# A change to a kernel

A Trainium2 kernel in raw Bass. Each change is traced through the code before it is run; then its result is given, and at the end why.

## The inputs

From the reference program:

~~~python
D_MODEL = 1024
BATCH = 1
SEQ = 256
DEPTH = 2
N_MIXERS = 2
N_SELF_HEADS = 12
N_MEM_HEADS = 4
HEAD_DIM = 64
SELF_WIDTH = N_SELF_HEADS * HEAD_DIM
MEM_WIDTH = N_MEM_HEADS * HEAD_DIM
MIX_WIDTH = SELF_WIDTH + MEM_WIDTH
N_MEM = 256
D_FF = -(-8 * D_MODEL // (3 * 256)) * 256
FOX_Q_BLOCK = 128
MOBA_BLOCK = 256
MOBA_TOPK = 3
MOBA_Q_CHUNK = 32
N_FOX_LAYERS = (DEPTH + 1) // 2
N_MOBA_LAYERS = DEPTH // 2
FOX_PROJ = 3 * SELF_WIDTH + N_SELF_HEADS + MEM_WIDTH
MOBA_PROJ = 3 * SELF_WIDTH + MEM_WIDTH
NEG = -1e30
RMS_EPS = 1e-6
DEPTH_2 = 1
CHUNK = 64
Q_BLOCK = 128
EPS = 1e-6
MLA_HEADS = 8
QK_NOPE = 64
QK_ROPE = 32
QK_HEAD = QK_NOPE + QK_ROPE
V_HEAD = 64
Q_LORA = 256
KV_LORA = 128
ROPE_THETA = 10000.0
LRU_WIDTH = 1024
LRU_BLOCKS = 8
LRU_BW = LRU_WIDTH // LRU_BLOCKS
CONV_WIDTH = 4
LRU_C = 8.0
PEER_HEADS = 8
N_KEYS = 128
N_EXPERTS = N_KEYS * N_KEYS
PEER_DKEY = 256
PEER_HALF = PEER_DKEY // 2
PEER_TOPK = 16
TOKEN_BLOCK = 128
_drawn_inputs = setup_inputs
def setup_inputs(seed=0):
    out = dict(first_inputs(seed))
    for name, value in second_inputs(seed + 1).items():
        if name != "x":
            out[name + "_2"] = value
    return out
def setup_inputs(seed=0):
    import zlib
    import numpy as np
    out = dict(_drawn_inputs(seed))
    spreads = {}
    factors = {'norm_mix': 3.374,
     'norm_mem': 8.0,
     'b_ada_2': 2.693,
     'norm1_g_2': 8.0,
     'q_a_norm_g_2': 8.0,
     'kv_a_norm_g_2': 8.0,
     'q_norm_g_2': 8.0,
     'k_norm_g_2': 8.0,
     'conv_b_2': 5.206,
     'b_rg_2': 30.474,
     'b_ig_2': 21.498,
     'norm2_g_2': 44.634}
    for name, (base, spread) in spreads.items():
        noise = np.random.default_rng([zlib.crc32(name.encode()), seed]).standard_normal(out[name].shape)
        drawn = base * np.exp(spread * noise) if base else spread * noise
        out[name] = __import__('jax').numpy.asarray(drawn.astype(out[name].dtype))
    for name, factor in factors.items():
        out[name] = (out[name] * factor).astype(out[name].dtype)
    return out
~~~

## The kernel

This version passes the check below. Parts that the changes do not touch are left out, as marked.

~~~python
from contextlib import ExitStack
import numpy as np
import concourse.bass as bass
from concourse import mybir
P = 128
T = 256
NB = T // P
D = 1024
KC = D // P
FF = 2816
NF = FF // P
HEADS = 12
ITEMS = 32
DH = 64
QKH = 96
# ... lines 16 to 18 left out
RING = 6
# ... lines 20 to 36 left out
EPS = 1e-6
# ... lines 38 to 41 left out
I32 = mybir.dt.int32
ALU = mybir.AluOpType
# ... lines 44 to 49 stand in the diff
         ("q", 3, 1), ("k", 3, 1), ("q", 4, 1), ("k", 4, 1), ("v", 4, 0), ("v", 5, 0),
         ("q", 5, 1), ("k", 5, 1), ("wo", 0, 1), ("wo", 1, 1)) + tuple(("wo", c, 0) for c in range(2, KC))
# ... lines 52 to 56 left out
NORM_BANK = 3
# ... lines 58 to 60 left out
PROJ_UNITS = [33, 32]
LAYER_AT = [0, PROJ_UNITS[0] + 3 * NF]
FUSED_AT = [LAYER_AT[0] + 5, LAYER_AT[1] + 4]
def stream_order():
    order = []
    for layer in range(2):
        at, gate = LAYER_AT[layer], 1 - layer
# ... lines 68 to 91 left out
    steps, at = [], 0
# ... lines 93 to 109 left out
N_UNITS = SPLIT_UNITS + 16
SIDE = 10
# ... lines 112 to 118 stand in the diff
SCORES_FROM = QUERIES_FROM + 3
FINAL_TAKEN = SCORES_FROM + 8 * 3 + 4 + 2
COLS = {}
_at = 0
for _name, _n in (("norm_mix0", 8), ("norm_mix1", 8), ("norm_mem0", 8), ("norm_mem1", 8), ("norm_ffn0", 8),
# ... lines 124 to 129 left out
CONST = {}
# ... lines 131 to 136 left out
def two_blocks(nc, wstream, x_t, mem_t, cols, const, head_gains, c_rows, positions, w_krope, w_uq, w_ukv,
               w_rg, w_ig, sub_keys, w_ada, expert_u, expert_v, out):
    with ExitStack() as ctx:
        def sb(name, shape, dt=F32):
            return ctx.enter_context(nc.sbuf_tensor(name, shape, dt))
# ... lines 142 to 144 left out
        def sem(name):
            return ctx.enter_context(nc.semaphore(name))
        ring = sb("ring", [P, RING * D])
        X = sb("X", [P, KC, T])
        X2L, = beneath("x2_lo", [P, 1, KC, T])
        XN = sb("XN", [P, KC, T])
# ... lines 151 to 153 left out
        MEM = sb("MEM", [P, KC, T])
        RECH, = beneath("rec_hi", [P, 1, KC, T])
        SQ = sb("SQ", [P, KC, T])
# ... lines 157 to 159 left out
        MEML, MEMH = beneath("mem_split", [P, 2, KC, T])
# ... lines 161 to 164 left out
        QT = attn[:, 0:2048].rearrange("p (c t) -> p c t", c=KC)
        KT = attn[:, 4096:6144].rearrange("p (c t) -> p c t", c=KC)
        V = attn[:, 6144:8192].rearrange("p (b e) -> p b e", b=NB)
# ... lines 168 to 174 left out
        MN = late[:, 6144:8192].rearrange("p (c t) -> p c t", c=KC)
        XC = MN
        XH, XL = beneath("x_split", [P, 2, KC, T])
        mid = sb("mid", [P, 8 * 259 + 4 * 768])
        LX = mid[:, 0:8 * 259].rearrange("p (c t) -> p c t", c=KC)
# ... lines 180 to 186 left out
        SC = soft[:, 4 * T:8 * T].rearrange("p (s t) -> p s t", s=4)
        PR = soft[:, 8 * T:12 * T].rearrange("p (s t) -> p s t", s=4)
# ... lines 189 to 213 left out
        RS = sb("RS", [P, T])
        RM = sb("RM", [P, T])
# ... lines 216 to 221 stand in the diff
        nmax = sb("nmax", [P, 8])
        ssum = sb("ssum", [P, 8])
        rsum = sb("rsum", [P, 8])
        FY, FG, FT, FQ = (mid[:, a * T:(a + 1) * T] for a in range(16, 20))
# ... lines 226 to 228 left out
        DG = soft[:, 0:2 * T]
# ... lines 230 to 239 left out
        S = mid[:, 0:4096]
# ... lines 241 to 271 left out
        ones = con[:, CONST["ones"]:CONST["ones"] + T]
# ... lines 273 to 277 left out
        def colv(name, c=0):
            return col[:, COLS[name] + c:COLS[name] + c + 1]
        PS = ctx.enter_context(nc.psum_tensor("PS", [P, 8, 512], F32))
        H2N = [PS[:, 4 + 2 * b:6 + 2 * b, :].rearrange("p a e -> p (a e)") for b in range(NB)]
        unit_landed = [sem(f"unit_landed{s}") for s in range(RING)]
# ... lines 283 to 285 left out
        mh_ready, ml_ready = sem("mh_ready"), sem("ml_ready")
        xh_ready, xl_ready = sem("xh_ready"), sem("xl_ready")
# ... lines 288 to 293 stand in the diff
        ada_landed = [sem(f"ada_landed{s}") for s in range(ADA_SLOTS)]
        ada_used = sem("ada_used")
        x_updated = sem("x_updated")
        tile_for = {"act": sem("tile_for_act"), "vec": sem("tile_for_vec"), "res": sem("tile_for_residual"),
                    "std": sem("sum_for_std")}
        took = {"act": sem("act_took"), "vec": sem("vec_took"), "res": x_updated, "std": sem("std_ready")}
        residual_squared, summed = sem("residual_squared"), sem("summed")
        squared, normed, mem_normed = sem("squared"), sem("normed"), sem("mem_normed")
        vec_step, act_step = sem("vec_step"), sem("act_step")
# ... lines 303 to 344 left out
            def due(s, k=1):
                awaited[s.name] = awaited.get(s.name, 0) + k
                return awaited[s.name]
            def one(s, k=1):
                made[s.name] = made.get(s.name, 0) + k
                return 1
            def own(s):
                return made[s.name]
# ... lines 353 to 363 left out
        def hi_of(u):
            return split_of(u)[:, 0:D]
        def lo_of(u):
            return split_of(u)[:, D:2 * D]
# ... lines 368 to 416 left out
        def _(sp):
            order = stream_order()
            def unit_rows(a, i=None):
                if i is None:
                    return wstream[a // DMAU][:, (a % DMAU) * D:(a % DMAU + 1) * D]
                return wstream[bass.ds(i * (RING // DMAU) + a // DMAU, 1)].rearrange("o p e -> (o p) e")[
                    :, (a % DMAU) * D:(a % DMAU + 1) * D]
            def load(u, a, i=None):
# ... lines 425 to 432 stand in the diff
                    if u == RING:
# ... lines 434 to 437 left out
                at += PROJ_UNITS[layer]
# ... lines 439 to 549 left out
        def _(pe):
            due, one, own = counts()
            free = {}
            made = {"act": 0, "vec": 0, "res": 0, "std": 0}
            unit = [0]
            def begin(bank):
                if bank in free:
                    pe.wait_ge(*free[bank])
            def handed(bank, by):
                made[by] += 1
                free[bank] = (took[by], made[by])
                return 1
# ... lines 562 to 567 left out
            def tile_T(bank, by, src, waits=None):
                begin(bank)
                w = next_unit()
                for k in range(KC):
                    if waits is not None:
                        pe.wait_ge(waits, due(waits))
                    mm = pe.matmul(PS[:, bank, 0:T], w(k), src[:, k, :], start=(k == 0), stop=(k == KC - 1))
# ... lines 575 to 581 stand in the diff
                        pe.wait_ge(hi_waits, due(hi_waits))
# ... lines 583 to 596 stand in the diff
                    if hi_waits is not None:
                        pe.wait_ge(hi_waits, due(hi_waits))
                        pe.wait_ge(lo_waits, due(lo_waits))
                    mm = pe.matmul(PS[:, bank, :].rearrange("p (s t) -> p s t", s=2), hi_of(u)[:, k * P:(k + 1) * P],
# ... lines 601 to 603 left out
                pe.wait_ge(units_begun, u + 1 if i is None else i * RING + (u + 1))
                for k in range(KC):
# ... lines 606 to 615 stand in the diff
                xh, xl = x
                pe.wait_ge(hi_ready, u + 1)
                pe.wait_ge(units_begun, u + 1)
                for b in range(NB):
                    for q in range(4):
                        k = 4 * half + q
                        whi, wlo = (w[:, q * T:(q + 1) * T] for w in (hi_of(u), lo_of(u)))
# ... lines 623 to 628 left out
                if half:
                    mm.then_inc(tile_for["act"], handed(bank, "act"))
            def norm_sum(bank, src, chunks, k=None, units=ones[:, 0:P]):
                begin(bank)
                for c in range(chunks):
                    if k is None:
# ... lines 635 to 644 stand in the diff
                    pe.matmul(PS[:, bank, 0:T], ident, ones, start=True, stop=True)
            def transpose_tile(bank, by, parts):
                begin(bank)
                for q, (src, m, n) in enumerate(parts):
                    mm = pe.transpose(PS[0:n, bank, q * P:q * P + m], src, ident[0:m, 0:m])
                mm.then_inc(tile_for[by], handed(bank, by))
            def group_scores(layer, g):
# ... lines 652 to 658 stand in the diff
                    if layer < 2 and g - 1 < MEM_GROUPS:
                        pe.wait_ge(exp_done, base + g)
# ... lines 661 to 663 left out
                rows = [slice(DH * hh, DH * hh + DH) if layer < 2 else slice(0, QKH) for hh in range(2)]
# ... lines 665 to 718 left out
            pair_taken = {}
            def first_block(layer):
                at, base = LAYER_AT[layer], group_base[layer]
# ... lines 722 to 739 stand in the diff
                    pe.wait_ge(const_loaded, 16)
                for s, (kind, c, _) in enumerate(FUSED[:-KC]):
                    u = FUSED_AT[layer] + s
# ... lines 743 to 758 stand in the diff
                        for b in range(NB):
                            mm = pe.transpose(PS[:, FQ_BANK, b * P:(b + 1) * P], FT[:, b * P:(b + 1) * P], ident)
                        mm.then_inc(tile_for["vec"], handed(FQ_BANK, "vec"))
# ... lines 762 to 788 left out
            def feed_forward(layer):
                base = NF * layer
                def early_gate_up(f, par, u):
                    for which, done in enumerate((gate_ready, up_ready)):
                        bank = ff_bank(layer, which, par)
                        begin(bank)
                        ready = (xh_ready, xl_ready) if f == 0 and which == 0 else (None, None)
# ... lines 796 to 846 left out
                made["res"] += KC
            pe.wait_ge(blank_set, 1)
            def start_busy(times):
                for _ in range(times):
# ... lines 851 to 859 stand in the diff
                feed_forward(layer)
            bank = banks[2]
            def pair_part(c):
                s = odd_squared if c % 2 else squared
                pe.wait_ge(s, due(s))
                for b in range(NB):
                    mm = pe.matmul(PS[:, 3, 2 * b:2 * b + 2], SQ[:, c, b * P:(b + 1) * P], two_sums[:, c, :],
# ... lines 867 to 951 left out
            for c in range(KC):
# ... lines 953 to 957 left out
                mm.then_inc(tile_for["act"], handed(at, "act"))
            before, earlier = None, None
            for c in range(16):
                proj(bank["merge", c], MERGE_AT + c, x2)
                if c < 4:
                    pe.wait_ge(qk_normed, due(qk_normed))
                    for g in range(2):
# ... lines 965 to 971 stand in the diff
                before, earlier = now, before
            pe.wait_ge(heads_lo, group_base[2] + len(groups[2]))
            for j in range(4):
                u = WA_AT + j
                for o in range(2):
                    at = bank["wa", 2 * j + o]
                    begin(at)
# ... lines 979 to 987 left out
                    mm.then_inc(tile_for["vec"], handed(at, "vec"))
            for c in range(KC):
                at, u = bank["wl", c], WL_AT + c
                begin(at)
                mm = split_T(PS[:, at, 0:T], u, None, RECH, RECL, *((rech_ready, recl_ready) if c == 0 else (None, None)))
                mm.then_inc(tile_for["vec"], handed(at, "vec"))
            for c in range(KC):
                at, u = bank["wo", c], WO2_AT + c
                begin(at)
# ... lines 997 to 1003 stand in the diff
                    for q in range(2):
# ... lines 1005 to 1007 left out
                mm.then_inc(tile_for["act"], handed(bank, "act"))
# ... lines 1009 to 1105 left out
            for k in range(EXPK):
# ... lines 1107 to 1113 left out
                if k in GATE_AT:
# ... lines 1115 to 1117 left out
                    mm = pe.matmul(PS[:, 4 + g, :], ones[:, 0:P], DGATE[:, g * 512:(g + 1) * 512], start=True, stop=True)
                    mm.then_inc(tile_for["act"], handed(4 + g, "act"))
# ... lines 1120 to 1122 left out
        @block.scalar
        def _(act):
# ... lines 1125 to 1130 stand in the diff
                for c in range(chunks):
                    if updated is not None:
                        act.wait_ge(updated, due(updated))
                    act.activation(dst[:, c, :], src[:, c, :], ACT.Square).then_inc(squared, 1)
            def early_table(func):
                act.activation(spare[:, 0:1], col[:, 0:1], func)
            def std(bank, width, dst=RS):
                act.wait_ge(tile_for["std"], due(tile_for["std"]))
                act.activation(dst[:], PS[:, bank, 0:T], ACT.Sqrt, bias=EPS, scale=1.0 / width).then_inc(took["std"], 1)
            def split_hi(u, i=None):
                if u >= SPLIT_UNITS:
                    return
                v = 16 * (u // RING + 1)
                act.wait_ge(unit_landed[u % RING], v if i is None else i * 16 + v)
                if u >= SPLITS and not fills_wait(u):
                    act.wait_ge(split_begun, u - 1 if i is None else i * RING + (u - 1))
                act.activation(hi_of(u), raw(u), ACT.Copy).then_inc(hi_ready, 1)
            def chunks_hi(dst, src, s, done, chunks=range(KC)):
                for c in chunks:
                    act.wait_ge(s, due(s))
                    act.activation(dst[:, c, :], src[:, c, :], ACT.Copy).then_inc(done, 1)
            def take(dst, src, func=ACT.Copy, **kw):
                act.wait_ge(tile_for["act"], due(tile_for["act"]))
                act.activation(dst, src, func, **kw).then_inc(took["act"], one(took["act"]))
            def group_exps(layer, g):
# ... lines 1156 to 1160 left out
                src, dst = score_banks(nk) if pair >= 6 else two(SC, g, nk), two(PR, g, nk)
# ... lines 1162 to 1166 left out
            def group_turned(layer, g):
# ... lines 1168 to 1172 left out
                act.activation(two(PT, g, nk), halves(6, nk), ACT.Copy).then_inc(pt_copied, 1)
            def group_heads(layer, g):
                pair, b = groups[layer][g]
# ... lines 1176 to 1182 stand in the diff
                act.wait_ge(lam_ready, 1)
                act.activation(spl[:, 1, :], spl[:, 0, :], ACT.Exp, scale=-1.0).then_inc(act_step, one(act_step))
                act.wait_ge(act_step, own(act_step))
                act.activation(FG[:], FG[:], ACT.Ln, bias=1.0).then_inc(fgate_logs, 1)
                act.activation(spl[:, 1, :], spl[:, 1, :], ACT.Ln, bias=1.0).then_inc(sp_ln, 1)
            def first_block(layer):
                at, bank = LAYER_AT[layer], banks[layer]
                def tile(kind, c):
# ... lines 1191 to 1213 stand in the diff
                        group_exps(layer, before)
                    if earlier is not None:
                        group_turned(layer, earlier)
                    if earliest is not None:
                        group_heads(layer, earliest)
# ... lines 1219 to 1225 stand in the diff
                    elif kind == "k":
                        take(KT[:, c, :], tile("k", c))
                    elif c % 2:
                        take(V[:, :, (c // 2) * T:(c // 2 + 1) * T], value_tile("v", c))
# ... lines 1230 to 1253 left out
            def feed_forward(layer):
# ... lines 1255 to 1294 left out
                for f in (NF - 2, NF - 1):
                    split_hi(u)
                    silu(f, f % 2)
                    if layer == 0:
                        half = KC // 2 * (f % 2)
                        chunks_hi(MEMH, MN, mem_normed, mh_ready, range(half, half + KC // 2))
                    product_hi(f, f % 2, True)
                    split_hi(u + 1)
                    split_hi(u + 2)
# ... lines 1304 to 1321 stand in the diff
            act.wait_ge(gsf_set, 1)
            for c in range(KC):
                act.wait_ge(x_updated, due(x_updated))
                act.activation(XGH[:, c, 0:T], X[:, c, :], ACT.Copy, scale=gsf[:, c:c + 1]).then_inc(xh_ready, 1)
                if c % 2 == 0:
                    act.activation(SQ[:, c, :], X[:, c, :], ACT.Square).then_inc(squared, 1)
            early_table(ACT.Sqrt)
            act.wait_ge(pair_sums, 1)
            act.activation(roots[:, 0, :], PS[:, 3, 0:2 * NB].rearrange("p (b j) -> p b j", b=NB)[:, :, 0], ACT.Sqrt,
                           bias=EPS, scale=1.0 / D).then_inc(root, 1)
# ... lines 1332 to 1349 left out
            for c in range(KC):
                split_hi(LX_AT + c + 2)
                act.wait_ge(tile_for["act"], due(tile_for["act"]))
                act.activation(XC[:, c, :], PS[:, bank["lx", c], 0:T], ACT.Identity, scale=colv("conv_w", 24 + c),
                               bias=colv("conv_b", c))
# ... lines 1355 to 1491 left out
            for n in range(GROUPS):
                for k in range(EXPK):
# ... lines 1494 to 1502 left out
                    if n == 8 and k - 1 in GATE_AT:
                        g = GATE_AT.index(k - 1)
                        take(G2[:, g * 512:(g + 1) * 512], PS[:, 4 + g, :])
# ... lines 1506 to 1509 left out
        @block.vector
# ... lines 1511 to 1526 stand in the diff
                                                     ALU.mult, ALU.mult).then_inc(done, one(done))
            def split_lo(u, i=None):
                if u >= SPLIT_UNITS:
                    return
                ve.wait_ge(hi_ready, u + 1 if i is None else i * RING + (u + 1))
                ve.tensor_tensor(lo_of(u), raw(u), hi_of(u).bitcast(F32), ALU.subtract).then_inc(units_begun, 1)
            def chunks_lo(dst, src, hi, ready, done, chunks=range(KC)):
                for c in chunks:
                    ve.wait_ge(ready, due(ready))
                    ve.tensor_tensor(dst[:, c, :], src[:, c, :], hi[:, c, :].bitcast(F32),
                                     ALU.subtract).then_inc(done, one(done))
            def gain(name):
                return col[:, COLS[name]:COLS[name] + 8]
            def group_tops(layer, g):
# ... lines 1541 to 1546 left out
                if pair < 6:
                    for hh in range(2):
                        h = 2 * pair + hh
                        if layer == 2:
                            ins = ve.scalar_tensor_tensor(scores[:, hh, :], src[:, hh, :], hs8[:, b, h:h + 1], chunked[:, T - nk:T],
                                                          ALU.mult, ALU.add)
                        elif layer == 0:
                            ins = ve.scalar_tensor_tensor(scores[:, hh, :], src[:, hh, :], FQ[:, b * P + h:b * P + h + 1],
                                                          causal[:, T - nk:T], ALU.add, ALU.add)
                        else:
                            ins = ve.scalar_tensor_tensor(scores[:, hh, :], dist[:, T - nk:T], slopes[h], src[:, hh, :],
# ... lines 1558 to 1563 left out
            def group_normalise(layer, g):
# ... lines 1565 to 1571 left out
                for hh in range(2):
                    ins = ve.tensor_scalar(probs[:, hh, :], probs[:, hh, :], rsum[:, a + hh:a + hh + 1], None, ALU.mult)
                ins.then_inc(p_ready, 1)
            def group_low(layer, g):
                pair, b = groups[layer][g]
                ve.wait_ge(heads_ready, group_base[layer] + g + 1)
                ve.tensor_tensor(low_heads(layer, pair)[:, b * P:(b + 1) * P], PS[:, 7, 0:P],
# ... lines 1579 to 1593 stand in the diff
                    if layer == 0 and s == 0:
# ... lines 1595 to 1597 left out
                        ve.scalar_tensor_tensor(spl[:, 0, :], spl[:, 4, :], 2.0, lam, ALU.mult, ALU.add).then_inc(vec_step, one(vec_step))
# ... lines 1599 to 1613 left out
                    if layer == 0 and (kind, c) == ("v", 1):
                        ve.wait_ge(tile_for["vec"], due(tile_for["vec"]))
                        ve.tensor_copy(FQ[:], PS[:, FQ_BANK, 0:T]).then_inc(took["vec"], one(took["vec"]))
                        ve.wait_ge(took["vec"], own(took["vec"]))
# ... lines 1618 to 1620 left out
                        split_lo(FUSED_AT[layer] + s + 1)
                    if before is not None:
# ... lines 1623 to 1628 stand in the diff
                            scale_norm(MN, MEM, gain("norm_mem1"), RM, mem_normed, range(2 * q, 2 * q + 2))
                        else:
# ... lines 1631 to 1677 left out
            def feed_forward(layer):
# ... lines 1679 to 1779 left out
                if layer:
                    ve.tensor_copy(XGH[:, :, T], mod[:, 0:8]).then_inc(vec_step, one(vec_step))
                    ve.wait_ge(vec_step, own(vec_step))
                    ve.tensor_tensor(XGH[:, :, T + 1], mod[:, 0:8], XGH[:, :, T].bitcast(F32), ALU.subtract).then_inc(shift2_set, 1)
                    ve.wait_ge(gsf_set, 1)
                for c in range(KC):
                    if c < KC - 2:
                        ve.wait_ge(down_part, (KC // 2 - 1) * layer + c // 2 + 1)
                    else:
# ... lines 1789 to 1799 stand in the diff
                    ve.tensor_copy(hs8[:, 0, 0:NB], pos_i[:, :]).then_inc(vec_step, one(vec_step))
# ... lines 1801 to 1804 left out
                ve.tensor_scalar(ang[:, 6 + b, q * 16:q * 16 + 16], ang[:, b, q * 16:q * 16 + 16],
                                      float(np.float32(1 / (2 * np.pi))), 0.25 * q, ALU.mult, ALU.add).then_inc(vec_step, one(vec_step))
# ... lines 1807 to 1817 left out
                for part in (p1, p2, p3):
                    dst = ang[:, 2 + b, q * 16:q * 16 + 16]
# ... lines 1820 to 1825 left out
                last = ve.tensor_scalar(dst, dst, float(np.nextafter(np.float32(np.pi), np.float32(0))),
# ... lines 1827 to 1847 left out
            def head_scale(s):
# ... lines 1849 to 1866 left out
                for dst, u, v in ((w[0], t1, cos), (w[1], t2, sin), (w[2], t1, sin), (w[3], t2, cos)):
                    ve.tensor_tensor(dst, u, v, ALU.mult).then_inc(vec_step, one(vec_step))
                    if dst is w[3]:
                        ve.wait_ge(vec_step, own(vec_step))
                ve.wait_ge(vec_step, own(vec_step))
                ve.tensor_tensor(t1, w[0], w[1], ALU.subtract).then_inc(vec_step, one(vec_step))
                ve.tensor_tensor(t2, w[2], w[3], ALU.add).then_inc(qk_normed, one(qk_normed))
# ... lines 1874 to 1889 stand in the diff
            bank = banks[2]
            def gained_lo(c):
                ve.wait_ge(xh_ready, due(xh_ready))
                ve.scalar_tensor_tensor(XGL[:, c, :], X[:, c, :], gsf[:, c:c + 1], XGH[:, c, 0:T].bitcast(F32),
                                        ALU.mult, ALU.subtract).then_inc(xl_ready, one(xl_ready))
# ... lines 1895 to 1897 left out
            ve.reciprocal(roots[:, 1, :], roots[:, 0, :]).then_inc(vec_step, one(vec_step))
# ... lines 1899 to 1910 left out
            for q, r in ((0, 5), (1, 1)):
                for b in range(NB):
                    ins = ve.tensor_scalar(DG[:, q * T + b * P:q * T + (b + 1) * P], ident, roots[:, r, b:b + 1], None, ALU.mult)
# ... lines 1914 to 1990 left out
                    ve.wait_ge(tile_for["vec"], due(tile_for["vec"]))
# ... lines 1992 to 2035 left out
                    ve.wait_ge(tile_for["vec"], due(tile_for["vec"]))
# ... lines 2037 to 2039 left out
                ve.wait_ge(tile_for["vec"], due(tile_for["vec"]))
# ... lines 2041 to 2264 left out
    units = []
    sw = HEADS * DH
    for layer in range(2):
# ... lines 2268 to 2278 left out
        gate, up = _tiles(n["w_gate_up"][layer][:, :FF]), _tiles(n["w_gate_up"][layer][:, FF:])
# ... lines 2280 to 2288 left out
    for pair in range(4):
        units += [wa[pair:pair + 1], wl[2 * pair:2 * pair + 2]]
    units += [_tiles(n["w_out_2"][0]), _tiles(n["w_query_2"][0])]
    units = np.concatenate(units)
    pad = N_UNITS - units.shape[0]
    if pad:
        units = np.concatenate([units, np.zeros((pad, P, D), units.dtype)])
# ... lines 2296 to 2348 left out
~~~

## The check

Each version is built for the chip and then run in the instruction-level simulator with its race detector on. The run must end, and the outputs must be finite and agree with the reference within bounds. A version can fail by a data race, a semaphore race, a deadlock, NaN or inf, wrong values, a read of memory that it has not written, or a refusal by the build. The simulator fills memory that was never written with NaN and refuses most reads of bytes that still belong to an earlier tile.

## Change 1, to the kernel above

~~~diff
--- before.py
+++ after.py
@@ -44,6 +44,7 @@
 ACT = mybir.ActivationFunctionType
 AXX = mybir.AxisListType.X
 LAYER_TILES = [21, 20]
+ACT_TILES = [6, 20]
 PAIRS = 4
 FUSED = (("qm", 0, 0), ("qm", 1, 1), ("q", 0, 1), ("k", 0, 1), ("v", 0, 1), ("v", 1, 0),
          ("q", 1, 1), ("k", 1, 1), ("q", 2, 1), ("k", 2, 1), ("v", 2, 0), ("v", 3, 0),
@@ -112,7 +113,7 @@
 N_UNITS += N_UNITS % DMAU
 GROUP_FROM = 4
 LATE_GROUPS = 5
-LX_TAKEN = sum(LAYER_TILES) + 3
+LX_TAKEN = sum(ACT_TILES) + 3
 LATENT_TAKEN = LX_TAKEN + KC + 1 + 8
 RGIG_TAKEN = LATENT_TAKEN + KC + KC
 QUERIES_FROM = RGIG_TAKEN + 16 + 4
@@ -216,6 +217,8 @@
         mod = sb("mod", [P, 48])
         adat = sb("adat", [P, ADA_SLOTS])
         spare = sb("spare", [P, 1])
+        first_row = sb("first_row", [P, 2])
+        token_scale = sb("token_scale", [P, 2, NB])
         blank = sb("blank", [P, P])
         gs1 = sb("gs1", [P, 8])
         gs2 = sb("gs2", [P, 8])
@@ -288,6 +291,7 @@
         fh_ready, fl_ready = sem("fh_ready"), sem("fl_ready")
         latent_loaded = sem("latent_loaded")
         blank_set, units_set = sem("blank_set"), sem("units_set")
+        row_set, scale_ready, fgate_ready = sem("row_set"), sem("scale_ready"), sem("fgate_ready")
         mem_landed = sem("mem_landed")
         cols_loaded, x_loaded, setup_loaded = sem("cols_loaded"), sem("x_loaded"), sem("setup_loaded")
         const_loaded = sem("const_loaded")
@@ -425,8 +429,8 @@
                 sp.dma_start(ring[:, (u % RING) * D:(u % RING + 1) * D], unit_rows(a, i)).then_inc(unit_landed[u % RING], 16)
             for layer in range(2):
                 at = LAYER_AT[layer]
-                for u in range(at, at + PROJ_UNITS[layer]):
-                    if u == 0:
+                for u in range(max(at, 1), at + PROJ_UNITS[layer]):
+                    if u == 1:
                         sp.wait_ge(mem_landed, 16)
                     if u == 2:
                         sp.wait_ge(x_loaded, 16)
@@ -575,7 +579,14 @@
                     if k == 0:
                         mm.then_inc(units_begun, 1)
                 mm.then_inc(tile_for[by], handed(bank, by))
-            def split_T(out, u, i, xh, xl, hi_waits=None, lo_waits=None):
+            def split_T(out, u, i, xh, xl, hi_waits=None, lo_waits=None, fine_first=False):
+                def fine_activations(last):
+                    for k in range(KC):
+                        if lo_waits is not None:
+                            pe.wait_ge(lo_waits, due(lo_waits))
+                        mm = pe.matmul(out, hi_of(u)[:, k * P:(k + 1) * P], xl[:, k, :], start=False,
+                                       stop=last and k == KC - 1)
+                    return mm
                 pe.wait_ge(hi_ready, u + 1 if i is None else i * RING + (u + 1))
                 for k in range(KC):
                     if hi_waits is not None:
@@ -583,14 +594,13 @@
                     mm = pe.matmul(out, hi_of(u)[:, k * P:(k + 1) * P], xh[:, k, :], start=(k == 0), stop=False)
                     if k == 0:
                         mm.then_inc(split_begun, 1)
+                if fine_first:
+                    fine_activations(False)
                 pe.wait_ge(units_begun, u + 1 if i is None else i * RING + (u + 1))
                 for k in range(KC):
-                    pe.matmul(out, lo_of(u)[:, k * P:(k + 1) * P], xh[:, k, :], start=False, stop=False)
-                for k in range(KC):
-                    if lo_waits is not None:
-                        pe.wait_ge(lo_waits, due(lo_waits))
-                    mm = pe.matmul(out, hi_of(u)[:, k * P:(k + 1) * P], xl[:, k, :], start=False, stop=(k == KC - 1))
-                return mm
+                    mm = pe.matmul(out, lo_of(u)[:, k * P:(k + 1) * P], xh[:, k, :], start=False,
+                                   stop=fine_first and k == KC - 1)
+                return mm if fine_first else fine_activations(True)
             def split_wide(bank, u, i, x, hi_waits=None, lo_waits=None):
                 pe.wait_ge(hi_ready, u + 1 if i is None else i * RING + (u + 1))
                 for k in range(KC):
@@ -606,10 +616,17 @@
                     mm = pe.matmul(PS[:, bank, 0:T], lo_of(u)[:, k * P:(k + 1) * P], x[:, 0, k, :], start=False,
                                    stop=(k == KC - 1), skip_group_check=True)
                 return mm
-            def proj(bank, u, x, waits=(None, None)):
+            def proj(bank, u, x, waits=(None, None), by="act", fine_first=False):
                 begin(bank)
-                mm = split_T(PS[:, bank, 0:T], u, None, x[0], x[1], *waits)
-                mm.then_inc(tile_for["act"], handed(bank, "act"))
+                mm = split_T(PS[:, bank, 0:T], u, None, x[0], x[1], *waits, fine_first=fine_first)
+                mm.then_inc(tile_for[by], handed(bank, by))
+            def scale_by_token(q, rs):
+                pe.wait_ge(scale_ready, q + 1)
+                for b in range(NB):
+                    at = T + 4 * q + 2 * b
+                    mm = pe.matmul(PS[:, 7, at:at + 2], rs[:, b * P:(b + 1) * P], first_row[:], start=True, stop=True)
+                made["act"] += 1
+                mm.then_inc(tile_for["act"], 1)
             def pair_half(bank, u, half, x):
                 if half == 0:
                     begin(bank)
@@ -635,10 +652,10 @@
                         pe.wait_ge(squared, due(squared))
                     mm = pe.matmul(PS[:, bank, 0:T], units, src[:, c, :], start=(c == 0), stop=(c == chunks - 1))
                 mm.then_inc(tile_for["std"], handed(bank, "std"))
-            def chunk_sum(bank):
+            def chunk_sum(bank, src=SQ, units=ones[:, 0:P]):
                 pe.wait_ge(summed, due(summed, KC - 1))
                 begin(bank)
-                pe.matmul(PS[:, bank, 0:T], ones[:, 0:P], SQ[:, 0, :], start=True, stop=True).then_inc(
+                pe.matmul(PS[:, bank, 0:T], units, src[:, 0, :], start=True, stop=True).then_inc(
                     tile_for["std"], handed(bank, "std"))
             def keep_busy(times, bank=6):
                 for _ in range(times):
@@ -652,7 +669,8 @@
                 pair, b = groups[layer][g]
                 nk, base = keys_of(pair, b), group_base[layer]
                 if g % 2 == 0:
-                    pe.wait_ge(took["act"], pair_taken[layer, pair])
+                    for by, count in pair_taken[layer, pair]:
+                        pe.wait_ge(took[by], count)
                 if layer == 2 and g == 4:
                     pe.wait_ge(took["vec"], late_taken)
                 if g >= 1:
@@ -722,18 +740,20 @@
                 bank = banks[layer]
                 mem, x = (MEMH, MEML), (XH, XL)
                 taken = {}
-                proj(bank["km", 0], at, mem, (mh_ready, ml_ready))
-                taken["km", 0] = made["act"]
+                scaled_by = "act" if layer else "vec"
+                proj(bank["km", 0], at, mem, (mh_ready, ml_ready), by=scaled_by, fine_first=layer == 0)
                 if layer:
-                    norm_sum(NORM_BANK, SQ, KC)
-                proj(bank["km", 1], at + 1, mem)
-                taken["km", 1] = made["act"]
+                    chunk_sum(NORM_BANK)
+                proj(bank["km", 1], at + 1, mem, by=scaled_by)
                 pair_half(bank["vm", 1], at + 2, 0, mem)
+                if layer == 0:
+                    chunk_sum(7, XN, start_units)
+                    scale_by_token(0, RM)
                 pair_half(bank["vm", 1], at + 3, 1, mem)
-                taken["vm", 0] = made["act"]
+                taken["vm", 1] = made["act"]
                 fresh = (xh_ready, xl_ready)
                 if layer == 0:
-                    proj(bank["gate", 0], at + 4, x, fresh)
+                    proj(bank["gate", 0], at + 4, x, fresh, by=scaled_by)
                     fresh = (None, None)
                 before, earlier = None, None
                 if layer == 0:
@@ -743,16 +763,16 @@
                     if kind == "v":
                         pair_half(bank["v", c | 1], u, c % 2, x)
                     else:
-                        proj(bank[kind, c], u, x, fresh)
+                        proj(bank[kind, c], u, x, fresh, by=scaled_by)
                         fresh = (None, None)
-                    taken[kind, c] = made["act"]
+                    taken[kind, c] = made["act" if kind == "v" else scaled_by]
+                    if kind == "qm":
+                        pair_taken[layer, 6 + c] = ((scaled_by, taken[kind, c]), ("act", taken["vm", 1]))
                     for p in range(6):
-                        if (kind, c) == ("k", p):
-                            pair_taken[layer, p] = taken["k", p]
-                        if (kind, c) == ("v", 2 * (p // 2) + 1) and p % 2 == 0:
-                            pair_taken[layer, p] = taken[kind, c]
-                    if kind == "qm":
-                        pair_taken[layer, 6 + c] = taken["qm", c]
+                        if (kind, c) == (("v", p + 1) if p % 2 == 0 else ("k", p)):
+                            pair_taken[layer, p] = ((scaled_by, taken["k", p]), ("act", taken["v", p | 1]))
+                    if layer == 0 and (kind, c) == ("qm", 1):
+                        scale_by_token(1, RS)
                     if layer == 0 and (kind, c) == ("v", 0):
                         pe.wait_ge(fcum_ready, due(fcum_ready))
                         begin(FQ_BANK)
@@ -851,9 +871,8 @@
                     pe.matmul(PS[:, 6, 0:P], blank[:], blank[:], start=True, stop=True)
             start_busy(STARTING)
             pe.wait_ge(units_set, 1)
-            norm_sum(0, SQ, KC, units=start_units)
-            start_busy(2)
-            norm_sum(3, XN, KC, units=start_units)
+            pe.wait_ge(row_set, 1)
+            norm_sum(3, SQ, KC, units=start_units)
             start_busy(4)
             for layer in range(2):
                 first_block(layer)
@@ -965,7 +984,7 @@
                         transpose_tile(bank["qk", 2 * c + g], ("act", "vec")[g],
                                        [(QKN[:, c, (4 * g + h) * QKH:(4 * g + h + 1) * QKH], P, QKH) for h in range(4)])
                     for pair in range(4):
-                        pair_taken[2, pair] = made["act"]
+                        pair_taken[2, pair] = (("act", made["act"]),)
                     late_taken = made["vec"]
                 now = c - LATE_GROUPS if LATE_GROUPS <= c < LATE_GROUPS + len(groups[2]) else None
                 attend(2, now, before, earlier)
@@ -997,7 +1016,7 @@
                 mm = split_T(PS[:, at, 0:T], u, None, YH, YL, *((yh_ready, yl_ready) if c == 0 else (None, None)))
                 mm.then_inc(tile_for["res"], handed(at, "res"))
             unit[0] = SPLIT_UNITS
-            due(normed, 5 * KC)
+            due(normed, 4 * KC)
             def key_scores(h, bank, blocks=range(NB)):
                 begin(bank)
                 for b in blocks:
@@ -1125,6 +1144,7 @@
             due, one, own = counts()
             act.dma_start(MEM[:], mem_t).then_inc(mem_landed, 16)
             act.dma_start(col[:], cols).then_inc(cols_loaded, 16)
+            act.dma_start(ring[:, 0:D], wstream[0][:, 0:D]).then_inc(unit_landed[0], 16)
             act.dma_start(X[:], x_t).then_inc(x_loaded, 16)
             act.wait_ge(blank_set, 1)
             def squares(src, chunks=KC, updated=None, dst=SQ):
@@ -1176,7 +1196,7 @@
                 act.wait_ge(pv_done, group_base[layer] + g + 1)
                 act.activation(HH[:, pair, b * P:(b + 1) * P], PS[:, 7, 0:P], ACT.Copy).then_inc(heads_ready, 1)
             def forget_gate():
-                act.wait_ge(took["act"], own(took["act"]))
+                act.wait_ge(fgate_ready, 1)
                 act.activation(FG[:], FY[:], ACT.Abs).then_inc(act_step, one(act_step))
                 act.wait_ge(act_step, own(act_step))
                 act.activation(FG[:], FG[:], ACT.Exp, scale=-1.0).then_inc(act_step, one(act_step))
@@ -1191,23 +1211,34 @@
                     return PS[:, bank[kind, c], 0:T]
                 def value_tile(kind, c):
                     return PS[:, bank[kind, c], :].rearrange("p (b e) -> p b e", b=NB)
-                split_hi(at + 2)
-                take(KT[:, 6, :], tile("km", 0))
-                if layer:
+                def take_values(cols, src, q):
+                    act.wait_ge(tile_for["act"], due(tile_for["act"]))
+                    for b in range(NB):
+                        ins = act.activation(V[:, b, cols], src[:, b, :], ACT.Copy, scale=token_scale[:, q, b:b + 1])
+                    ins.then_inc(took["act"], one(took["act"]))
+                def take_scale(q):
+                    at = T + 4 * q
+                    take(token_scale[:, q, :], PS[:, 7, at:at + 2 * NB].rearrange("p (b j) -> p b j", b=NB)[:, :, 0])
+                    act.wait_ge(took["act"], own(took["act"]))
+                if layer == 0:
+                    split_hi(at + 3)
+                    split_hi(at + 4)
+                    std(7, D)
+                    take_scale(0)
+                    split_hi(at + 5)
+                    take_values(slice(768, D), value_tile("vm", 1), 0)
+                    split_hi(at + 6)
+                else:
+                    split_hi(at + 2)
+                    take(KT[:, 6, :], tile("km", 0))
                     early_table(ACT.Sqrt)
                     std(3, D)
-                split_hi(at + 3)
-                if layer == 0:
+                    split_hi(at + 3)
+                    take(KT[:, 7, :], tile("km", 1))
+                    split_hi(at + 4)
                     chunks_hi(XH, XN, normed, xh_ready)
-                take(KT[:, 7, :], tile("km", 1))
-                split_hi(at + 4)
-                if layer:
-                    chunks_hi(XH, XN, normed, xh_ready)
-                take(V[:, :, 768:D], value_tile("vm", 1))
-                split_hi(at + 5)
-                if layer == 0:
-                    split_hi(at + 6)
-                    take(FY[:], tile("gate", 0), ACT.Identity, bias=colv("b_f"))
+                    take(V[:, :, 768:D], value_tile("vm", 1))
+                    split_hi(at + 5)
                 before, earlier, earliest = None, None, None
                 for s, (kind, c, _) in enumerate(FUSED[:-KC]):
                     if before is not None:
@@ -1219,7 +1250,12 @@
                     split_hi(FUSED_AT[layer] + s + 2)
                     if layer == 0 and s == 0:
                         forget_gate()
-                    if kind == "q":
+                    if layer == 0:
+                        if (kind, c) == ("qm", 1):
+                            take_scale(1)
+                        elif kind == "v" and c % 2:
+                            take_values(slice((c // 2) * T, (c // 2 + 1) * T), value_tile("v", c), 1)
+                    elif kind == "q":
                         take(QT[:, c, :], tile("q", c), scale=DH ** -0.5)
                     elif kind == "qm":
                         take(QT[:, 6 + c, :], tile("qm", c), scale=DH ** -0.5)
@@ -1304,18 +1340,23 @@
                     u += 3
             act.activation(spare[:, 0:1], blank[:, 0:1], ACT.Sqrt)
             act.wait_ge(mem_landed, 16)
-            squares(MEM)
-            std(0, D, RM)
+            act.wait_ge(cols_loaded, 16)
+            for c in range(KC):
+                act.activation(MEMH[:, c, :], MEM[:, c, :], ACT.Copy, scale=colv("norm_mem0", c)).then_inc(mh_ready, 1)
+            split_hi(0)
+            std(3, D, RM)
+            split_hi(1)
             act.wait_ge(x_loaded, 16)
-            squares(X, dst=XN)
-            split_hi(0)
-            std(3, D)
-            chunks_hi(MEMH, MN, mem_normed, mh_ready)
-            split_hi(1)
-            act.wait_ge(cols_loaded, 16)
+            for c in range(KC):
+                act.activation(XN[:, c, :], X[:, c, :], ACT.Square).then_inc(residual_squared, 1)
+            split_hi(2)
+            for c in range(KC):
+                act.activation(XH[:, c, :], X[:, c, :], ACT.Copy, scale=colv("norm_mix0", c)).then_inc(xh_ready, 1)
             for layer in range(2):
                 if layer:
-                    squares(X, updated=x_updated)
+                    for c in range(KC):
+                        act.wait_ge(x_updated, due(x_updated))
+                        act.activation(SQ[:, c, :], X[:, c, :], ACT.Square).then_inc(residual_squared, 1)
                 first_block(layer)
                 feed_forward(layer)
             bank = banks[2]
@@ -1511,16 +1552,21 @@
         def _(ve):
             due, one, own = counts()
             slopes = [2.0 ** (-8.0 * (h + 1) / HEADS) for h in range(HEADS)]
-            def invert_rms(dst=RS):
+            def invert_rms(dst=RS, done=vec_step):
                 ve.wait_ge(took["std"], due(took["std"]))
-                ve.reciprocal(dst[:], dst[:]).then_inc(vec_step, one(vec_step))
-                ve.wait_ge(vec_step, own(vec_step))
-            def add_square(c):
+                ve.reciprocal(dst[:], dst[:]).then_inc(done, one(done))
+                ve.wait_ge(done, own(done))
+            def add_square(c, t=SQ):
                 ve.wait_ge(residual_squared, due(residual_squared))
                 if c:
                     if c > 1:
                         ve.wait_ge(summed, own(summed))
-                    ve.tensor_tensor(SQ[:, 0, :], SQ[:, 0, :], SQ[:, c, :], ALU.add).then_inc(summed, one(summed))
+                    ve.tensor_tensor(t[:, 0, :], t[:, 0, :], t[:, c, :], ALU.add).then_inc(summed, one(summed))
+            def gained_parts(dst, src, name, hi, ready, done):
+                for c in range(KC):
+                    ve.wait_ge(ready, due(ready))
+                    ve.scalar_tensor_tensor(dst[:, c, :], src[:, c, :], colv(name, c), hi[:, c, :].bitcast(F32),
+                                            ALU.mult, ALU.subtract).then_inc(done, one(done))
             def scale_norm(dst, src, gain, rs, done, chunks=range(KC)):
                 for c in chunks:
                     ve.scalar_tensor_tensor(dst[:, c, :], src[:, c, :], gain[:, c:c + 1], rs[:],
@@ -1579,15 +1625,37 @@
                                  HH[:, pair, b * P:(b + 1) * P].bitcast(F32), ALU.subtract).then_inc(heads_lo, 1)
             def first_block(layer):
                 at, bank = LAYER_AT[layer], banks[layer]
+                def take_scaled(dst, tile, rs, scale=None):
+                    ve.wait_ge(tile_for["vec"], due(tile_for["vec"]))
+                    src = PS[:, bank[tile], 0:T]
+                    if scale is None:
+                        ins = ve.tensor_tensor(dst, src, rs[:], ALU.mult)
+                    else:
+                        ins = ve.scalar_tensor_tensor(dst, src, scale, rs[:], ALU.mult, ALU.mult)
+                    ins.then_inc(took["vec"], one(took["vec"]))
                 if layer:
                     split_lo(at + 2)
                     invert_rms()
                     scale_norm(XN, X, gain("norm_mix1"), RS, normed)
                     split_lo(at + 3)
-                chunks_lo(XL, XN, XH, xh_ready, xl_ready)
-                split_lo(at + 4)
-                split_lo(at + 5)
-                if layer == 0:
+                    chunks_lo(XL, XN, XH, xh_ready, xl_ready)
+                    split_lo(at + 4)
+                    split_lo(at + 5)
+                else:
+                    for c in range(KC):
+                        add_square(c, XN)
+                    split_lo(at + 2)
+                    invert_rms(RM, scale_ready)
+                    split_lo(at + 3)
+                    gained_parts(XL, X, "norm_mix0", XH, xh_ready, xl_ready)
+                    split_lo(at + 4)
+                    invert_rms(RS, scale_ready)
+                    split_lo(at + 5)
+                    for c in range(2):
+                        take_scaled(KT[:, 6 + c, :], ("km", c), RM)
+                    take_scaled(FY[:], ("gate", 0), RS)
+                    ve.wait_ge(took["vec"], own(took["vec"]))
+                    ve.tensor_scalar(FY[:], FY[:], colv("b_f"), None, ALU.add).then_inc(fgate_ready, one(fgate_ready))
                     split_lo(at + 6)
                 before, earlier, earliest = None, None, None
                 for s, (kind, c, _) in enumerate(FUSED[:-KC]):
@@ -1623,6 +1691,9 @@
                         group_normalise(layer, before)
                     if earliest is not None:
                         group_low(layer, earliest)
+                    if layer == 0 and kind != "v":
+                        heads = KT[:, c, :] if kind == "k" else QT[:, c + (6 if kind == "qm" else 0), :]
+                        take_scaled(heads, (kind, c), RS, None if kind == "k" else DH ** -0.5)
                     if s in FREE_STEPS:
                         q = FREE_STEPS.index(s)
                         if layer == 0:
@@ -1789,11 +1860,15 @@
                         ve.wait_ge(down_done, base + NF)
                     ve.tensor_tensor(X[:, c, :], X[:, c, :], PS[:, 4 + c // 2, (c % 2) * T:(c % 2 + 1) * T],
                                               ALU.add).then_inc(x_updated, one(x_updated))
+                    if layer == 0 and c:
+                        add_square(c - 1)
                     if layer and c % 2:
                         ve.wait_ge(x_updated, own(x_updated))
                         ve.tensor_tensor(SQ[:, c, :], X[:, c, :], X[:, c, :], ALU.mult).then_inc(odd_squared, 1)
                 if layer:
                     split_lo(u - 1)
+                else:
+                    add_square(KC - 1)
                 ve.wait_ge(x_updated, own(x_updated))
             def trig(b, q):
                 if b == 0 and q == 0:
@@ -1874,16 +1949,16 @@
                 ve.wait_ge(qk_normed, own(qk_normed))
             ve.memset(blank[:], 0.0).then_inc(blank_set, 1)
             ve.memset(start_units, 1.0).then_inc(units_set, 1)
+            ve.memset(first_row[:], 0.0).then_inc(vec_step, one(vec_step))
+            ve.wait_ge(vec_step, own(vec_step))
+            ve.memset(first_row[0:1, 0:1], 1.0).then_inc(row_set, 1)
+            ve.wait_ge(mem_landed, 16)
+            for c in range(KC):
+                ve.tensor_tensor(SQ[:, c, :], MEM[:, c, :], MEM[:, c, :], ALU.mult).then_inc(squared, 1)
             ve.wait_ge(cols_loaded, 16)
-            invert_rms(RM)
-            scale_norm(MN, MEM, gain("norm_mem0"), RM, mem_normed)
-            invert_rms()
+            gained_parts(MEML, MEM, "norm_mem0", MEMH, mh_ready, ml_ready)
             split_lo(0)
-            chunks_lo(MEML, MN, MEMH, mh_ready, ml_ready)
             split_lo(1)
-            split_lo(2)
-            scale_norm(XN, X, gain("norm_mix0"), RS, normed)
-            split_lo(3)
             for layer in range(2):
                 first_block(layer)
                 feed_forward(layer)
~~~

### Trace

1. Hunks in order.
- `ACT_TILES = [6, 20]` replaces `LAYER_TILES` in `LX_TAKEN`.
- New SBUF tensors `first_row` [128,2] and `token_scale` [128,2,2]; new semaphores `row_set`, `scale_ready`, `fgate_ready`.
- SP: unit 0 leaves its loop, and `mem_landed` is awaited at u = 1.
- PE: `split_T` gains `fine_first`, `proj` gains `by`; `scale_by_token` writes bank 7, columns 256 to 263; `chunk_sum` takes operands; `pair_taken` holds pairs of counts; layer 0 tiles go to "vec"; one `norm_sum` at the start; `due(normed, 4 * KC)`.
- ACT: loads unit 0; `forget_gate` waits on `fgate_ready`; new `take_scale` and `take_values`; the start writes MEMH, XN, XH; layer 1 squares increment `residual_squared`.
- DVE: `invert_rms(done)`, `add_square(t)`, `gained_parts`, `take_scaled`, `add_square` at the end of FFN 0, memsets of `first_row`, squares of MEM into SQ.

2. Do the tile counts agree? Layer 0 "act" tiles on PE: scale 0, vm, scale 1, v1, v3, v5, which is 6 = `ACT_TILES[0]`. ACT takes them in that order. The old total 2+1+1+2+6+6+3 = 21 matches `LAYER_TILES[0]`. "vec" tiles on PE: km0, km1, gate, qm0, qm1, q0, k0, FQ (s = 4), q1 and on to k5. DVE takes km0, km1, gate, s = 0 to 3, FQ at s = 5, q1 at s = 6. The two orders coincide. Other uses of `LAYER_TILES` would be in lines left out.

3. The removed blocks and their waits.
- `squared`: 24 increments and three `norm_sum` calls become 8 DVE increments and one call.
- `normed`: 8 increments go, with ACT's layer 0 `chunks_hi` and 8 from PE's `due`.
- `mem_normed`: 8 increments and 8 waits go together.
- `summed`: each new run of eight `add_square` calls gives 7, and each new `chunk_sum` takes `due(summed, KC - 1)`.
- `took["std"]`: 1 is `std(3, D, RM)`, 2 is `std(7, D)`; the two `invert_rms` calls wait on 1 and 2 and raise `scale_ready` to 1 and 2.
All five balance.

4. Can the start deadlock? ACT `split_hi(3)` needs at most `split_begun` 2, given by unit 1, which follows unit 0 with `ml_ready` and `split_lo(0)`, both early on DVE. `split_hi(4)` needs 3 (unit 2). `std(7)` needs `chunk_sum`, which needs `summed` 7 and `split_lo(2)`. `take_scale(0)` needs `scale_ready` 1, raised before `split_lo(3)`. `split_hi(5)` needs unit 3 begun. DVE frees the km banks only after `split_lo(5)`, so the vm bank must differ from them; the `banks` table is left out. No cycle appears in the printed lines.

5. End of FFN 0. DVE `add_square(c - 1)` follows the update of chunk c and waits for ACT's square of chunk c − 1, which waits on `x_updated`. At c = 1 chunk 0 is already updated; `add_square(7)` comes after the last update. ACT reaches the squares after its last `split_hi`, whose printed waits are `unit_landed` and `split_begun`, not the X updates. In `add_square`, c = 1 waits for two squares and c > 1 waits `own(summed)`, which covers the same-engine read of `t[:, 0, :]`.

6. Operands and first reads. `first_row` is zeroed, `vec_step` is awaited, one element is set, and PE waits `row_set`. The matmul has lhsT [128,128] and rhs [128,2], giving `rs[0, t]` in column 0 for token t. `take_scale` picks j = 0, shape [128,2], and `act.wait_ge(took["act"], own(...))` precedes its use as `scale`. `take_scaled` has one PSUM input. MEMH is written after `mem_landed` and `cols_loaded`; DVE reads MEM after `mem_landed`, and X through `xh_ready`, which follows `x_loaded` on ACT. `FY` is written, awaited with `own(took["vec"])`, biased, then released by `fgate_ready`. Every new name has its writer first.

7. Values. Keys and queries are scaled per token along the free axis by RM or RS, and values per partition by `token_scale`. The gain sits in the hi and lo parts: `src * gain - hi`. With `fine_first` the group has one `start` and its `stop` on the last lo matmul. The arithmetic equals the old normalisation up to rounding.

8. `pair_taken`. Even p is set at ("v", p+1), after k0, k2, k4. Odd p is set at ("k", p), after v1, v3, v5. Memory pairs wait for qm on "vec", which covers km, and for vm on "act". Every key exists when it is read.

9. Bank 7, second use. `scale_by_token(1, RS)` writes columns 260 to 263 at s = 1. It waits `scale_ready` 2, which follows `took["std"]` 2, so the read by `std(7)` is over. It also follows `hi_ready` 7 for unit 6, and `split_hi(at + 6)` stands after `take_scale(0)` and its own wait. Both earlier ACT reads of the bank are closed. Later PV writes need probabilities that ACT copies after `take_scale(1)`.

10. Bank 7, first use. PE runs `chunk_sum(7, XN, start_units)`, whose matmul writes `PS[:, 7, 0:T]` and raises `tile_for["std"]` to 2. The next lines are `pe.wait_ge(scale_ready, q + 1)` with q = 0 and two matmuls into `PS[:, 7, 256:258]` and `PS[:, 7, 258:260]`, on all 128 partitions. ACT's `std(7, D)` reads `PS[:, 7, 0:T]` once `tile_for["std"]` is 2.
Is PE's write ordered after that read? `scale_ready` 1 comes from `invert_rms(RM, scale_ready)`, which waits `took["std"]` 1 only, the bank 3 root. `scale_by_token` has no `begin(7)`, so `free[7] = (took["std"], 2)` is not awaited.
Is the read ordered after the write? Before `std(7)` ACT waits `unit_landed[4]` and `split_begun` 3, raised by unit 2, ahead of `chunk_sum`. The wait on `tile_for["act"]` 1, the completion of these matmuls, comes only in `take_scale(0)`, after `std(7)`.
Neither direction has an edge, and the completion of one matmul releases both sides. The bytes are disjoint, but the Trainium skill, page "PSUM — Partial Sum Buffer", states that a TensorE write and a ScalarE read on the same bank and quadrant collide even on disjoint columns, that the reader mostly gets wrong data, and that guards must go by bank. This is an unordered PE write against an ACT read in bank 7.

11. Unit 0. ACT's DMA fills `ring[:, 0:D]` from `wstream[0][:, 0:D]`, equal to `unit_rows(0)`, and adds 16 to `unit_landed[0]`; `split_hi(0)` waits for 16. The reload at u = 6 keeps its lines, partly left out.

12. Weighing. Counts, values and first writes hold, and no wait cycle is printed. The missing order of step 10 exists on every schedule and is met in the first units of layer 0, before anything that depends on omitted lines later on. If only overlapping bytes were compared the version could pass, since `start=True` clears bits and leaves the sums. The forecast is a data race in the form of a bank 7 conflict between `scale_by_token(0, RM)` and `std(7, D)`.

Verdict before the run: it fails with a data race (chance of passing: 33 in 100).

### Result

The version failed with a data race.

~~~text
PsumBankConflict: PSUM bank conflict (core 0): Activation READ(PS) and the earlier PE WRITE(PS) both use PSUM bank 7, partitions 0-31, and nothing orders them: the earlier instruction is PE instruction #100 and engine Activation is only synchronized with PE instructions through #98.
Prior Instruction I-2720 :  PE Matmult out=[dt.float32@PS_set+3842:[[4096, 128], [1, 2]]] in=[dt.float32@first_row_set:[[2, 128], [1, 2]], dt.float32@RM_set+128:[[256, 128], [1, 128]]] start_tensor_calc=True stop_tensor_calc=True tile_size=(128, 128) tile_position=(0, 0)  update:S[tile_for_act]++1
Current Instruction I-8820 : ACT Activation wait:S[sum_for_std]>=2 out=[dt.float32@RS_set:[[256, 128], [1, 256]]] in=[dt.float32@PS_set+3584:[[4096, 128], [1, 256]], 0.000001, 0.0009765625, 0] func=ActivationFunctionType.Sqrt  update:S[std_ready]++1
~~~

## Trying a fix

Step 10 found it: PE #100 is a `scale_by_token(0, RM)` matmul into bank 7 (`first_row`, `RM` operands); I-8820 is `std(7, D)`, synchronized only through #98. The write must await `std_ready` 2; `begin(7)` supplies that, and `handed` guards later writers.

~~~diff
--- before.py
+++ after.py
@@ -622,10 +622,10 @@
                 mm.then_inc(tile_for[by], handed(bank, by))
             def scale_by_token(q, rs):
+                begin(7)
                 pe.wait_ge(scale_ready, q + 1)
                 for b in range(NB):
                     at = T + 4 * q + 2 * b
                     mm = pe.matmul(PS[:, 7, at:at + 2], rs[:, b * P:(b + 1) * P], first_row[:], start=True, stop=True)
-                made["act"] += 1
-                mm.then_inc(tile_for["act"], 1)
+                mm.then_inc(tile_for["act"], handed(7, "act"))
             def pair_half(bank, u, half, x):
                 if half == 0:
~~~

PE now waits for `took["std"]` 2 before the matmuls of `scale_by_token(0, RM)` and for `took["act"]` 1 before those of `scale_by_token(1, RS)`. `std(7, D)` needs only `chunk_sum`, already issued, and `split_hi(4)`, which needs unit 2 begun; no cycle appears. `handed` keeps the count of "act" tiles. The risk is a second conflict in omitted bank tables or attention lines that the first one hid, so passing is likely but not sure. Chance of passing: 77 in 100.

The patched version passed the check.

The patched version passed in the simulator, not on a chip: PE now waits until `std(7, D)` has read bank 7. The patch cures the fault and gives up the overlap of the scale matmuls with that read. `handed` protects only writers that call `begin(7)`. The try's "needs only" is too strong: besides `chunk_sum` and `split_hi(4)`, which it names, `split_hi(3)` and the squares of X also stand before `std(7, D)` in ACT's queue; none of their printed waits is on the scale matmuls. No run tested `begin(7)` without `handed`, so nothing shows that `handed` is needed.

## Why change 1 failed

The Trainium skill, page "PSUM — Partial Sum Buffer", decides it: a TensorE write and a ScalarE read in one bank and quadrant collide even on disjoint columns. Where the two overlap in time on a chip, the run ends with status 1004 and the read mostly returns wrong values. Before the change the starting roots read banks 0 and 3, and these matmuls did not exist.

The trace in hindsight. Step 10 decided the case, and its missing `begin(7)` was the repair. Its clause "the completion of one matmul releases both sides" is false: PE does not wait for the completion of the `chunk_sum` matmul; ACT does, while PE waits for `scale_ready` 1. The doubt in step 12, whether only overlapping bytes are compared, is settled: the message goes by bank and partitions. Step 4 rested on the left-out `banks` table, step 11 on left-out reload waits, and step 2 on left-out uses of `LAYER_TILES`; the patched version keeps those lines and passed. That run does not test the order that step 9 gives for the second use of bank 7, since `begin(7)` now also waits there for `took["act"]` 1; the printed lines support step 9.

To carry over. When a change adds an access to a PSUM bank, list every access by another engine to the same bank and quadrant, and find for each an order in one direction, through a semaphore or a chain of them; disjoint columns give no protection.
